# A change to a kernel

A Trainium2 kernel in raw Bass. Each change is traced through the code before it is run; then its result is given, and at the end why.

## The inputs

From the reference program:

~~~python
D_MODEL = 1024
BATCH = 1
SEQ = 256
DEPTH = 2
GRID_W = 64
CTX_LEN = 256
EPS = 1e-6
POOL_WINDOWS = (2, 4, 8, 16)
POOL_GROUPS = 4
POOL_GROUP_DIM = D_MODEL // 16
POOL_WIDTH = POOL_GROUPS * POOL_GROUP_DIM
SGU_CHUNK = 128
SGU_HEADS = 4
SGU_HEAD_DIM = D_MODEL // 16
SGU_WIDTH = SGU_HEADS * SGU_HEAD_DIM
NA_HEAD_DIM = 64
NA_HEADS = D_MODEL // 128
NA_WIDTH = NA_HEADS * NA_HEAD_DIM
NA_KH = 8
NA_KW = 16
ROPE_THETA = 10000.0
N_BRANCH = 3
D_FF = 4 * D_MODEL
P_END = POOL_WIDTH
U_END = P_END + SGU_WIDTH
VS_END = U_END + SGU_WIDTH
Q_END = VS_END + NA_WIDTH
K_END = Q_END + NA_WIDTH
V_END = K_END + NA_WIDTH
PROJ_COLS = V_END + N_BRANCH * D_MODEL
SPLIT_POINTS = (P_END, U_END, VS_END, Q_END, K_END, V_END)
N_MIXERS = 3
D_FF_2 = 4 * D_MODEL
NORM_EPS = 1e-6
ROPE_BASE = 10000.0
A_HEADS = 8
A_DQK = D_MODEL // (2 * A_HEADS)
A_DV = D_MODEL // A_HEADS
A_CHUNK = 128
A_IN = 2 * A_HEADS * A_DQK + A_HEADS * A_DV + D_MODEL + 4 * A_HEADS
SWA_HEADS = 16
def setup_inputs(seed=0):
    out = dict(first_inputs(seed))
    for name, value in second_inputs(seed + 1).items():
        if name != "x":
            out[name + "_2"] = value
    return out
def setup_inputs(seed=0):
    import zlib
    import numpy as np
    out = dict(_drawn_inputs(seed))
    spreads = {}
    factors = {'na_rpb': 7.042,
     'norm_mix_2': 6.592,
     'norm_ffn_2': 4.599,
     'mlstm_head_norm_2': 8.0,
     'swa_sink_2': 8.0,
     'final_norm_2': 2.797}
    for name, (base, spread) in spreads.items():
        noise = np.random.default_rng([zlib.crc32(name.encode()), seed]).standard_normal(out[name].shape)
        drawn = base * np.exp(spread * noise) if base else spread * noise
        out[name] = jnp.asarray(drawn.astype(out[name].dtype))
    for name, factor in factors.items():
        out[name] = (out[name] * factor).astype(out[name].dtype)
    return out
~~~

## The kernel

This version passes the check below. Parts that the changes do not touch are left out, as marked.

~~~python
from contextlib import ExitStack
import numpy as np
import concourse.bass as bass
from concourse import mybir
F32 = mybir.dt.float32
F32R = mybir.dt.float32r
ALU = mybir.AluOpType
ACT = mybir.ActivationFunctionType
AX_X = mybir.AxisListType.X
P = 128
D = 1024
KC = D // P
LAT = 256
CTX = 256
ALL = LAT + CTX
# ... lines 16 to 18 left out
GRID = 64
HD = 64
QSCALE = HD ** -0.5
RPB_H, RPB_W = 15, 31
SLOTS = 3
TILE = 2048
MH = 8
# ... lines 26 to 30 left out
V_FIN = V_N2 + 4 * KC
# ... lines 32 to 35 left out
A_ROPE, A_MASK = 768, 1280
# ... lines 37 to 42 left out
    def phase(kind, tiles=(), units=0, mods=(), per=1, every=1, skip=0, splits=0, **kw):
        ph = dict(kind=kind, norm=n["norm"], head=n["head"], x=n["x"], y=n["y"], u=n["u"], mu=n["mu"], **kw)
        mods = list(mods)
        steps = []
# ... lines 47 to 59 left out
        ph.update(steps=steps, end=n["u"])
# ... lines 61 to 69 left out
    for layer in range(4):
        block, l = layer // 2, layer % 2
# ... lines 72 to 115 left out
def build(nc, io):
    plan = make_plan()
    ctx = ExitStack()
    with ctx:
        def sb(name, shape, dtype=F32):
            return ctx.enter_context(nc.sbuf_tensor(name, shape, dtype))
        def sem(name):
            return ctx.enter_context(nc.semaphore(name))
# ... lines 124 to 136 left out
        bias = sb("bias", [P, 2, 512])
# ... lines 138 to 143 left out
        ident = sb("ident", [P, P])
# ... lines 145 to 161 left out
        PS = ctx.enter_context(nc.psum_tensor("PS", [P, 8, 512], F32))
# ... lines 163 to 178 left out
        G = scr[0:MH, :, :, :].rearrange("p a b n -> p (a b) n")
# ... lines 180 to 182 left out
        grow = bias[0:MH, :, :]
# ... lines 184 to 187 left out
        sqb = scr[:, 0, :, :]
        ssum = pt[:, 0, 0, :, :].rearrange("p b n -> p (b n)")
# ... lines 190 to 203 left out
        s_ctxld = sem("context_loaded")
# ... lines 205 to 211 left out
        s_std = sem("std_ready")
        s_nrm = sem("normed_ready")
        s_dve = sem("dve_step")
        s_act = sem("act_step")
# ... lines 216 to 222 stand in the diff
        s_prob = sem("probs_ready")
        s_tr = sem("transposed")
        s_pta = sem("probsT_by_act")
        s_ptd = sem("probsT_by_dve")
        s_pv = sem("pv_done")
        s_o = sem("attn_out_ready")
        s_y = sem("gated_branch_added")
        s_sgu = sem("sgu_normed")
        s_lnv = sem("ln_var")
        s_lns = sem("ln_std")
# ... lines 233 to 238 stand in the diff
        s_W = sem("m_weighted")
        s_rc = sem("m_denominator_ready")
        s_scaled = sem("m_forward_scaled")
        s_P = sem("m_probs_ready")
# ... lines 243 to 262 left out
        for ph in plan:
# ... lines 264 to 311 left out
        def push_mods(st):
            for key in st["mods"]:
                layer, b, half = key
# ... lines 315 to 322 left out
        for ph in plan:
# ... lines 324 to 333 left out
        release, inner = [], 0
        for ph in plan:
# ... lines 336 to 345 left out
        def wait_units(eng, n):
            for b in range(4):
                if (n - b + 3) // 4 > 0:
                    eng.wait_ge(s_free[b], (n - b + 3) // 4)
# ... lines 350 to 372 left out
        def nbias(ph, i):
            return 8 * ph["l"] + i
# ... lines 375 to 384 left out
        before = None
        for ph in plan:
# ... lines 387 to 392 left out
        def mod_vectors(key):
            layer, b, _ = key
            return 2 if layer % 2 == 0 or b < 4 else 1
        rpb = io["na_rpb"]
        block = ctx.enter_context(nc.Block())
        @block.sync
        def _(sp):
            for dst, src in ((vec[:, :], io["vec"]), (unit[:, :], io["unit"])):
                sp.dma_start(dst, src).then_inc(s_vec, 16)
            sent = [0]
            def send(upto):
                for t in range(sent[0], upto):
                    if t >= SLOTS:
                        what, count, _ = stream[t - SLOTS]
                        sp.wait_ge(s_wl if what == "split" else s_mtile, count)
# ... lines 408 to 413 stand in the diff
                             (sgub[:, :, :], io["sgub"]), (gateb[:, :], io["gateb"]),
                             (sink[:, :], io["swa_sink_2"].partition_broadcast(P)),
                             (h[:, :, 0:LAT], io["xT"].rearrange("(k p) n -> p k n", p=P))):
                sp.dma_start(dst, src).then_inc(s_const, 16)
            for ph in plan:
                kind = ph["kind"]
                if kind == "load_ctx":
                    if ph["block"] == 1:
                        sp.wait_ge(s_xl, ph["x"])
                    sp.dma_start(h[:, :, LAT:ALL], io[f"ctxT{ph['block']}"].rearrange("(k p) n -> p k n", p=P)
                                 ).then_inc(s_ctxld, 16)
                elif kind == "aux":
                    if ph["layer"] > 0:
                        wait_units(sp, ph["u"])
                    if ph["block"] == 0:
# ... lines 429 to 431 left out
                        sp.dma_start(win, io["pool_win"].rearrange("p (k g n) -> p k g n", k=2, g=4)).then_inc(s_aux, 16)
                    elif ph["l"] == 0:
                        parts = ((A_MF, 2048, io["m_mask"]),)
                    else:
# ... lines 436 to 441 stand in the diff
                    if st["s"] is not None and st["s"] + 1 in split_raw:
                        send(split_raw[st["s"] + 1] + 1)
                if kind == "mod0":
                    send(split_raw[0] + 1)
            sp.wait_ge(s_fin, 2 * KC)
            sp.dma_start(io["out"].rearrange("(k p) n -> p k n", p=P), h[:, :, 0:LAT]).then_inc(s_out, 16)
            sp.wait_ge(s_out, 16)
        AUX_LANDED = [80, 160, 176, 208]
        CONST = 112
        @block.tensor
        def _(pe):
# ... lines 453 to 456 left out
            def bank(u):
                if u >= 4:
                    pe.wait_ge(s_free[u % 4], u // 4)
                return PS[:, u % 4, :]
# ... lines 461 to 465 left out
            def fm(u, w, c, src, n, ks=range(KC), wait_input=None):
                out = bank(u)[:, 0:n]
                for k in ks:
                    if wait_input is not None:
                        pe.wait_ge(s_xl, wait_input + k + 1)
                    mm = product(out, [view8(x)[:, k, c] for x in w], [x[:, k, 0:n] for x in src],
                                 k == ks[0], k == ks[-1])
                mm.then_inc(s_unit, 1)
            def tokm(u, w, tt, wait_input=None):
                out = bank(u)[:, 0:256]
                for k in range(KC):
                    if wait_input is not None:
                        pe.wait_ge(s_xl, wait_input + k + 1)
                    mm = product(out, [x[:, k, P * tt:P * tt + P] for x in (a_h, a_l)],
                                 [view8(x)[:, k, :] for x in w], k == 0, k == KC - 1)
                mm.then_inc(s_unit, 1)
            def first_tile(st, need, token_major=False, pitch=P):
                w, n_units = tile(st), st["units"]
                outs = [bank(st["u"] + j) for j in range(n_units)]
                for k in range(KC):
                    pe.wait_ge(s_xl, need + k + 1)
                    for j in range(n_units):
                        if token_major:
                            mm = product(outs[j][:, 0:256], [x[:, k, P * j:P * j + P] for x in (a_h, a_l)],
                                         [view8(x)[:, k, :] for x in w], k == 0, k == KC - 1)
                        else:
                            mm = product(outs[j][:, 0:cols], [view8(x)[:, k, pitch * j:pitch * j + P] for x in w],
                                         [x[:, k, 0:cols] for x in (a_h, a_l)], k == 0, k == KC - 1)
                        if k == KC - 1:
                            mm.then_inc(s_unit, 1)
                mod_unit(st)
            def mod_unit(st):
# ... lines 498 to 503 left out
                for s in range(mod_vectors(st["mods"][-1])):
                    for c in range(4):
                        mm = nc.tensor.matmul(out[:, c, s:s + 1], acc[:, s, P * c:P * c + P], unit[:, 0:1],
                                              start=True, stop=True)
                mm.then_inc(s_mcsum, 1)
            PA, PM = (a_h, a_l), (m_h, m_l)
            for ph in plan:
# ... lines 511 to 518 left out
                    nc.tensor.matmul(PS[:, 4, 0:ph["width"]], ones[:, :], ssum[:, 0:ph["width"]],
                                     start=True, stop=True).then_inc(s_sqm, 1)
                elif kind == "b1_in":
                    first_tile(ph["steps"][0], ph["x"] - KC, token_major=True)
# ... lines 523 to 534 left out
                        nc.tensor.matmul(bank(u + c)[:, 0:LAT], rot[:, ph["block"], :], src,
                                         start=True, stop=True).then_inc(s_unit, 1)
                elif kind == "pool_sgu":
                    nseg = cols // LAT
                    pe.wait_ge(s_aux, AUX_LANDED[ph["layer"]])
                    for pair in range(2):
# ... lines 541 to 549 left out
                        mm.then_inc(s_unit, 1)
# ... lines 551 to 557 left out
                    pe.wait_ge(s_sgu, ph["layer"] + 1)
                    sw = aux[:, A_SGU:A_SGU + 512].rearrange("p (g n) -> p g n", g=4)
                    for pair in range(2):
# ... lines 561 to 569 left out
                        mm.then_inc(s_unit, 1)
                        u += 1
                elif kind == "ff1":
                    first_tile(ph["steps"][0], ph["x"] - KC)
# ... lines 574 to 578 left out
                elif kind == "attn":
                    wait_units(pe, u)
                    n = len(ph["heads"])
                    def scores(i):
# ... lines 583 to 589 left out
                        mm.then_inc(s_sc, 1)
                    def turn(i):
                        x = ph["head"] + i
                        nk = head_parts(ph, i)[4]
                        pe.wait_ge(s_prob, x + 1)
                        if x >= 1:
                            pe.wait_ge(s_pta, x)
                            pe.wait_ge(s_ptd, x)
                        for qt in range(2):
                            for k in range(nk // P):
                                mm = nc.tensor.transpose(PS[:, 4 + qt, P * k:P * k + P],
                                                         scr[:, x % 2, qt, P * k:P * k + P], ident[:, :])
                        mm.then_inc(s_tr, 1)
                    def values(i):
                        x = ph["head"] + i
                        _, _, v, out_base, nk, _ = head_parts(ph, i)
                        pe.wait_ge(s_pta, x + 1)
                        pe.wait_ge(s_ptd, x + 1)
                        if x >= 2:
                            pe.wait_ge(s_o, x - 1)
                        o = PS[out_base:out_base + HD, 6 + x % 2, 0:LAT]
                        for k in range(nk // P):
                            mm = nc.tensor.matmul(o, v[:, k, :], pt[:, x % 2, :, k, :],
                                                  start=(k == 0), stop=(k == nk // P - 1))
                        mm.then_inc(s_pv, 1)
# ... lines 615 to 623 left out
                elif kind == "merge":
                    pe.wait_ge(s_o, ph["head"])
# ... lines 626 to 635 left out
                elif kind == "to_h" and ph["src"] != "ff":
                    if ph["src"] == "attn":
                        pe.wait_ge(s_o, ph["head"])
                    for i, st in enumerate(ph["steps"]):
                        w = tile(st)
                        for c in range(2):
                            fm(st["u"] + c, w, slice(P * c, P * c + P), PA if ph["src"] == "a" else PM, cols,
                               wait_input=ph["x"] - KC if i == 0 and ph["src"] != "attn" else None)
                        mod_unit(st)
                elif kind == "to_h":
                    for i in range(2):
                        u = ph["steps"][8 * i + 7]["u"]
                        for kb in range(8):
# ... lines 649 to 652 left out
                            for c in range(4):
                                out = (bank(u + c) if kb == 0 else PS[:, (u + c) % 4, :])[:, 0:cols]
                                for k in range(4):
                                    mm = product(out, [view4(x)[:, k, P * c:P * c + P] for x in w],
                                                 [x[:, k, 0:cols] for x in hidden_pair(g)], kb == 0 and k == 0,
                                                 kb == 7 and k == 3)
                                if kb == 7:
                                    mm.then_inc(s_unit, 1)
                            if kb < 7:
                                mm.then_inc(s_inner, 1)
                            mod_unit(st)
                elif kind == "m_in":
                    first_tile(ph["steps"][0], ph["x"] - KC, False, MH)
                    for i, st in enumerate(ph["steps"][1:], 1):
                        w, u = tile(st), st["u"]
                        for j in range(st["units"]):
                            if 5 <= i < 9:
                                tokm(u + j, w, j)
                            else:
                                fm(u + j, w, slice(P * j, P * j + P), PA, ALL)
                        mod_unit(st)
                elif kind == "m_gates":
                    pe.wait_ge(s_gr, 1)
                    out = bank(u).rearrange("p (w t g n) -> p w t g n", w=2, t=4, g=2, n=32)
                    for what in range(2):
                        for d in range(2):
                            src = G[:, 2 * d + 1, :] if what == 0 else Bc[:, d, :]
                            for tt in range(4):
                                mm = nc.tensor.transpose(out[:, what, tt, d, 0:MH], src[:, P * tt:P * tt + P],
                                                         ident[0:MH, 0:MH])
                    mm.then_inc(s_unit, 1)
# ... lines 684 to 697 stand in the diff
                        base = HD * (hh % 2)
# ... lines 699 to 707 stand in the diff
                        for k in range(k0, 4):
# ... lines 709 to 714 stand in the diff
                        for k in range(k0, 4):
                            mm = nc.tensor.matmul(PS[:, 6 + hh % 2, P * qt:P * qt + P], mv[:, k, P * hh:P * hh + P],
                                                  pt[:, b % 2, 0, k - k0, :], start=(k == k0), stop=(k == 3))
                        mm.then_inc(s_mpv, 1)
                    def mean_square(hh):
                        pe.wait_ge(s_msq, hh + 1)
# ... lines 721 to 733 stand in the diff
                    first_tile(ph["steps"][0], ph["x"] - KC)
                    for i, st in enumerate(ph["steps"][1:], 1):
                        w, u = tile(st), st["u"]
                        for j in range(st["units"]):
                            if i == 5:
                                tokm(u + j, w, j)
                            else:
                                fm(u + j, w, slice(P * j, P * j + P), PA, ALL if i == 4 else LAT)
                        mod_unit(st)
        @block.scalar
        def _(act):
# ... lines 745 to 750 left out
            def copy_unit(u, out, src_cols, func=ACT.Copy, m=P, **kw):
                act.wait_ge(s_unit, u + 1)
                nc.scalar.activation(out, PS[0:m, u % 4, src_cols], func, **kw).then_inc(s_free[u % 4], 1)
            def round_w(n):
# ... lines 755 to 757 left out
                if n >= 2:
                    act.wait_ge(*release[n - 2])
# ... lines 760 to 765 left out
            def round_hidden(ph, g):
# ... lines 767 to 769 left out
                act.wait_ge(s_ff, 32 * ph["layer"] + 4 * (g % 8) + 4)
# ... lines 771 to 778 left out
            for ph in plan:
# ... lines 780 to 784 left out
                elif kind == "norm":
                    n0 = ph["norm"]
                    act.wait_ge(s_sqm, n0 + 1)
                    nc.scalar.activation(rs[:, 0:ph["width"]], PS[:, 4, 0:ph["width"]], ACT.Sqrt,
                                         bias=unit[:, 1:2]).then_inc(s_std, 1)
                    which, b = ph["which"], ph["block"]
                    if not ph["final"]:
                        act.wait_ge(s_mcol, mod_unit_of[ph["layer"], 6 * which + 3] + 1)
                    for k in range(KC):
                        act.wait_ge(s_nrm, KC * n0 + k + 1)
                        if ph["final"]:
                            nc.scalar.activation(h[:, k, 0:LAT], nrm[:, k % 2, 0:LAT], ACT.Copy,
                                                 scale=vec[:, V_FIN + KC * b + k:V_FIN + KC * b + k + 1]
                                                 ).then_inc(s_fin, 1)
                            continue
                        for s, c in segs(ph["width"]):
                            ins = nc.scalar.activation(a_h[:, k, c], nrm[:, k % 2, c], ACT.Identity,
                                                       bias=mod[:, ph["layer"] % 2, 24 * which + k, s:s + 1])
                        ins.then_inc(s_xh, 1)
                elif kind == "b1_in":
                    for i, st, u in steps_of(ph):
                        for j in range(st["units"]):
# ... lines 807 to 812 left out
                            elif i in (3, 4):
                                act.wait_ge(s_unit, u + j + 1)
                                nc.scalar.activation(
                                    qT[:, 2 * (i - 3) + j, 0:cols].rearrange("p (q n) -> p q n", n=P)[:, :, ::-1],
                                    PS[:, (u + j) % 4, 0:cols].rearrange("p (q n) -> p q n", n=P), ACT.Copy,
                                    scale=QSCALE).then_inc(s_free[(u + j) % 4], 1)
# ... lines 819 to 837 left out
                elif kind == "merge":
# ... lines 839 to 841 left out
                    for i, st, u in steps_of(ph):
# ... lines 843 to 854 left out
                        if i == 13:
                            act.wait_ge(*release[ph["steps"][12]["s"]])
# ... lines 857 to 861 left out
                elif kind == "attn":
                    n = len(ph["heads"])
                    def exps(i):
                        x = ph["head"] + i
                        nk = head_parts(ph, i)[4]
                        act.wait_ge(s_nm, x + 1)
                        if x >= 2:
                            act.wait_ge(s_tr, x - 1)
                        for qt in range(2):
                            if ph["block"] == 1:
                                hh = ph["heads"][i][1]
                                nc.scalar.activation(esink[:, x % 2, qt:qt + 1], sink[:, hh:hh + 1], ACT.Exp,
                                                     bias=nmax[:, x % 2, qt:qt + 1])
                            ins = nc.scalar.activation(scr[:, x % 2, qt, 0:nk], PS[:, 2 * (x % 2) + qt, 0:nk], ACT.Exp,
                                                       bias=nmax[:, x % 2, qt:qt + 1],
# ... lines 877 to 892 left out
                elif kind == "m_in":
                    for i, st, u in steps_of(ph):
                        if i == 1:
                            for d in range(2):
                                step(nc.scalar.activation(Bc[:, d, :], G[:, 2 * d + 1, :], ACT.Abs))
                                step(nc.scalar.activation(Bc[:, d, :], Bc[:, d, :], ACT.Exp, scale=-1.0))
                                nc.scalar.activation(Bc[:, d, :], Bc[:, d, :], ACT.Ln, bias=1.0).then_inc(s_ga, 1)
                        if i == 5:
                            act.wait_ge(s_gd, 1)
                            nc.scalar.activation(Bc[:, :, :], Bc[:, :, :], ACT.Exp, scale=-1.0).then_inc(s_gr, 1)
                        for j in range(st["units"]):
# ... lines 904 to 907 left out
                            elif i < 5:
                                copy_unit(u + j, (mq if i < 3 else mk)[:, 2 * ((i - 1) % 2) + j, :], slice(0, 512),
                                          scale=1.0 if i < 3 else QSCALE)
                            elif i >= 9:
                                copy_unit(u + j, sigo[:, 2 * (i - 9) + j, :], slice(0, 512), ACT.Sigmoid)
                elif kind == "m_heads":
                    def decay(b):
                        nk = ALL if b % 4 < 2 else CTX
                        act.wait_ge(s_D, b + 1)
                        nc.scalar.activation(mbuf(b)[:, :, 0:nk], mbuf(b)[:, :, 0:nk], ACT.Exp).then_inc(s_A, 1)
                    def scale(b):
                        x = mbuf(b)[:, 0, 0:ALL if b % 4 < 2 else CTX]
                        act.wait_ge(s_rc, b + 1)
                        nc.scalar.activation(x, x, ACT.Copy, scale=den[:, b % 2, 1, 0:1]).then_inc(s_scaled, 1)
                    def turned(b):
                        nk = ALL if b % 4 < 2 else CTX
                        act.wait_ge(s_mt, b + 1)
                        if b >= 2:
                            act.wait_ge(s_mpv, b - 1)
                        nc.scalar.activation(pt[:, b % 2, 0, 0:nk // P, :],
                                             PS[:, 4 + b % 2, 0:nk].rearrange("p (k n) -> p k n", n=P), ACT.Copy
                                             ).then_inc(s_mpt, 1)
                    def head_out(hh):
                        act.wait_ge(s_mpv, 4 * hh + 4)
                        nc.scalar.activation(hs[:, hh, :], PS[:, 6 + hh % 2, :], ACT.Copy).then_inc(s_mo, 1)
                    def deviation(hh):
                        act.wait_ge(s_mvar, hh + 1)
                        nc.scalar.activation(msq[:, hh, :], msq[:, hh, :], ACT.Sqrt).then_inc(s_mrs, 1)
                    def round_out(hh):
# ... lines 937 to 955 stand in the diff
                    round_out(MH - 1)
                elif kind == "s_in":
                    for i, st, u in steps_of(ph):
                        for j in range(st["units"] if i < 4 else 0):
                            copy_unit(u + j, sq_[:, 2 * i + j, :], slice(0, LAT), scale=QSCALE)
        @block.vector
        def _(dve):
# ... lines 963 to 970 left out
            def copy_unit(u, out, src_cols):
                dve.wait_ge(s_unit, u + 1)
                V.tensor_copy(out, PS[:, u % 4, src_cols]).then_inc(s_free[u % 4], 1)
            def split_w(n):
# ... lines 975 to 977 left out
                if n >= 2:
                    dve.wait_ge(*release[n - 2])
                V.tensor_tensor(w_l[:, n % 2, :], ring[:, split_raw[n] % SLOTS, :], w_h[:, n % 2, :].bitcast(F32),
                                ALU.subtract).then_inc(s_wl, 1)
            def mod_tile(key, st):
                layer, b, half = key
# ... lines 984 to 989 left out
                last = [None, None]
                for k in range(4):
                    for v in range(nv):
                        if last[v] is not None:
                            dve.wait_ge(s_dve, last[v])
# ... lines 995 to 1006 left out
            def mod_columns(st):
                if st["modu"] is None:
                    return
                layer, b, _ = st["mods"][-1]
# ... lines 1011 to 1017 left out
                if b in (3, 9):
                    which = 0 if b == 3 else 1
# ... lines 1020 to 1042 left out
            for ph in plan:
# ... lines 1044 to 1050 left out
                elif kind == "norm":
# ... lines 1052 to 1069 left out
                    for k in range(KC):
                        if ph["final"]:
                            dve.wait_ge(s_fin, KC * ph["block"] + k + 1)
# ... lines 1073 to 1142 left out
                elif kind == "attn":
# ... lines 1144 to 1146 left out
                    def rowmax(i):
# ... lines 1148 to 1163 left out
                        V.tensor_scalar(m, m, -1.0, None, ALU.mult).then_inc(s_nm, 1)
# ... lines 1165 to 1175 left out
                    def probs_t(i):
# ... lines 1177 to 1181 left out
                        V.tensor_copy(pt[:, x % 2, 1, 0:nk // P, :],
                                      PS[:, 5, 0:nk].rearrange("p (k n) -> p k n", n=P)).then_inc(s_ptd, 1)
                    def out(i):
# ... lines 1185 to 1192 left out
                        V.tensor_tensor(lo, src, hi.bitcast(F32), ALU.subtract).then_inc(s_o, 1)
# ... lines 1194 to 1225 left out
                elif kind == "to_h":
                    dve.wait_ge(s_mcol, mod_unit_of[ph["layer"], 2 * ph["gate"] + 1] + 1)
# ... lines 1228 to 1240 left out
                elif kind == "m_in":
                    def scan_rows(d):
# ... lines 1243 to 1246 left out
                        if d == 0:
                            parts = (slice(LAT, ALL), slice(0, LAT))
                            last = (slice(ALL - 1, ALL), None)
                        else:
                            parts = (slice(ALL - 1, LAT - 1, -1), slice(LAT - 1, None, -1))
                            last = (slice(LAT, LAT + 1), None)
# ... lines 1253 to 1267 left out
                    for i, st, u in steps_of(ph):
# ... lines 1269 to 1273 left out
                        for j in range(st["units"] if 5 <= i < 9 else 0):
                            copy_unit(u + j, mv[:, j, 256 * (i - 5):256 * (i - 5) + 256], slice(0, 256))
                elif kind == "m_gates":
                    wait_units(dve, u)
                    for d in range(2):
                        ins = V.tensor_copy(grow[:, d, :], G[:, 2 * d, :])
                    step(ins)
                    dve.wait_ge(s_unit, u + 1)
                    src = PS[:, u % 4, :].rearrange("p (w t g n) -> p w t g n", w=2, t=4, g=2, n=32)
                    for what in range(2):
                        for d in range(2):
                            ins = V.tensor_scalar(tm[:, what, :, :, d], src[:, what, :, d, 0:MH],
                                                  -1.0 if what == 0 else 1.0, None, ALU.mult)
# ... lines 1287 to 1289 left out
                elif kind == "m_heads":
                    dve.wait_ge(s_aux, AUX_LANDED[2])
                    mask = aux[:, A_MF:A_MF + 2048].rearrange("p (d q n) -> p d q n", d=2, q=2)
                    wait_units(dve, u)
                    def args(b, d):
                        hh, qt = b // 4, b % 4
# ... lines 1296 to 1302 stand in the diff
                                                     scalar=tm[:, 0, qt, hh, d:d + 1],
                                                     in1=mask[:, d, qt % 2, 0:nk], op0=ALU.add, op1=ALU.min)
                        if d == 1:
                            ins.then_inc(s_D, 1)
                    def variance(hh):
                        dve.wait_ge(s_mms, hh + 1)
                        V.tensor_scalar(msq[:, hh, :], PS[:, 6 + hh % 2, :], D / MDV, EPS, ALU.mult, ALU.add
                                        ).then_inc(s_mvar, 1)
                    def normed(hh):
                        r = msq[:, hh, :]
                        dve.wait_ge(s_mrs, hh + 1)
                        step(V.reciprocal(r, r))
                        V.scalar_tensor_tensor(out=hs[:, hh, :], in0=hs[:, hh, :],
# ... lines 1316 to 1351 stand in the diff
                    normed(MH - 1)
                    k = MH - 1
                    rest_x(ph["x"] + k, a_l[:, k, :], hs[:, k, :], a_h[:, k, :])
                elif kind == "s_in":
                    for i, st, u in steps_of(ph):
                        for j in range(st["units"] if i >= 4 else 0):
                            if i == 4:
                                copy_unit(u + j, sk[:, j, :], slice(0, 512))
                            else:
                                copy_unit(u + j, sv[:, j, :], slice(0, 256))
        @block.gpsimd
# ... lines 1363 to 1389 stand in the diff
                    ins.then_inc(s_sq, 1)
            def rest_hidden(ph, g):
                x0 = ph["x"]
                cols = ph["cols"]
# ... lines 1394 to 1399 left out
            def gated(hh):
                pool.wait_ge(s_hn, hh + 1)
                nc.gpsimd.tensor_tensor(hs[:, hh, :], hs[:, hh, :], sigo[:, hh, :], ALU.mult).then_inc(s_hs, 1)
            for ph in plan:
# ... lines 1404 to 1410 left out
                elif kind == "ff1":
                    for i in range(32):
                        wait_unit(pool, ph["steps"][i // 2]["u"] + i % 2)
                        x = hid[:, i, 0:cols]
                        nc.gpsimd.tensor_tensor(x, x, x, ALU.mult).then_inc(s_ff, 1)
                        if i == 27:
                            rest_hidden(ph, 0)
# ... lines 1418 to 1454 stand in the diff
                        pool.wait_ge(s_mo, hh + 1)
                        nc.gpsimd.tensor_tensor(msq[:, hh, :], hs[:, hh, :], hs[:, hh, :], ALU.mult).then_inc(s_msq, 1)
                        if hh:
                            gated(hh - 1)
                    gated(MH - 1)
_SHAPES = None
def shape_constants():
# ... lines 1462 to 1464 left out
    c["ident"] = np.eye(P, dtype=np.float32)
# ... lines 1466 to 1526 left out
def kernel(**inputs):
# ... lines 1528 to 1533 left out
    for name, x in arrays.items():
        x = np.ascontiguousarray(x)
        sent[f"in_{name}"] = x
        io[name] = nc.dram_tensor(f"in_{name}", x.shape, F32, kind="ExternalInput").ap()
    io["out"] = nc.dram_tensor("outT", (D, LAT), F32, kind="ExternalOutput").ap()
# ... lines 1539 to 1541 left out
~~~

## The check

Each version is built for the chip and then run in the instruction-level simulator with its race detector on. The run must end, and the outputs must be finite and agree with the reference within bounds. A version can fail by a data race, a semaphore race, a deadlock, NaN or inf, wrong values, a read of memory that it has not written, or a refusal by the build. The simulator fills memory that was never written with NaN and refuses most reads of bytes that still belong to an earlier tile.

## Change 1, to the kernel above

~~~diff
--- before.py
+++ after.py
@@ -216,7 +216,7 @@
         s_pool = sem("pool_step")
         s_ff = sem("hidden_ready")
         s_bias = sem("bias_ready")
-        s_biasld = sem("bias_loaded")
+        s_biasld = [sem(f"bias_loaded_{i}") for i in range(2)]
         s_sc = sem("scores_done")
         s_nm = sem("max_ready")
         s_exp = sem("exp_done")
@@ -233,6 +233,7 @@
         s_ga = sem("gate_exp")
         s_gd = sem("gate_rows_ready")
         s_gr = sem("guard_ready")
+        s_rows = sem("m_decay_rows_ready")
         s_qk = sem("m_qk_done")
         s_D = sem("m_decay_args")
         s_A = sem("m_decay_ready")
@@ -408,6 +409,14 @@
                     for put, src in stream[t][2]:
                         sp.dma_start(put(ring[:, t % SLOTS, :]), src).then_inc(s_slot[t % SLOTS], 16)
                 sent[0] = max(sent[0], upto)
+            def load_bias(ph, i):
+                hh = ph["heads"][i][1]
+                for r in range(4):
+                    off = (8 * ph["l"] + hh) * RPB_H * RPB_W + (7 - r) * RPB_W + 15 - (GRID - 1)
+                    src = bass.AP(rpb.tensor, rpb.offset + off, [[1, GRID], [RPB_W, 4], [1, GRID]])
+                    dst = bias[GRID * (1 - r % 2):GRID * (1 - r % 2) + GRID, hh % 2,
+                               LAT * (r // 2):LAT * (r // 2) + LAT]
+                    sp.dma_start(dst.rearrange("p (i c) -> p i c", i=4), src).then_inc(s_biasld[i % 2], 16)
             send(SLOTS)
             for dst, src in ((ones[:, :], io["ones"]),
                              (ident[:, :], io["ident"]), (rot[:, :, :], io["rot"]),
@@ -436,6 +445,12 @@
                         parts = ((A_ROPE, 512, io["rope2"]), (A_MASK, 512, io["swa_mask"]))
                     for off, n, src in parts:
                         sp.dma_start(aux[:, off:off + n], src).then_inc(s_aux, 16)
+                elif kind == "attn" and ph["block"] == 0:
+                    wait_units(sp, ph["u"])
+                    for i in range(8):
+                        if i >= 2:
+                            sp.wait_ge(s_nm, ph["head"] + i - 1)
+                        load_bias(ph, i)
                 for st in ph["steps"]:
                     for key in st["mods"]:
                         send(mod_raw[key] + 1)
@@ -684,14 +699,15 @@
                 elif kind == "m_heads":
                     wait_units(pe, u)
                     pe.wait_ge(s_aux, AUX_LANDED[2])
+                    def decay_rows(hh):
+                        if hh:
+                            pe.wait_ge(s_D, 4 * hh)
+                        for d in range(2):
+                            mm = nc.tensor.matmul(PS[:, d, :], ident[0:MH, hh:hh + 1].broadcast_to([MH, P]),
+                                                  grow[:, d, :], start=True, stop=True)
+                        mm.then_inc(s_rows, 1)
                     def qk(b):
                         hh, qt = b // 4, b % 4
-                        if qt == 0:
-                            if b:
-                                pe.wait_ge(s_D, b)
-                            for d in range(2):
-                                nc.tensor.matmul(PS[:, d, :], ident[0:MH, hh:hh + 1].broadcast_to([MH, P]),
-                                                 grow[:, d, :], start=True, stop=True)
                         if b >= 2:
                             pe.wait_ge(s_W, b - 1)
                         c0 = 0 if qt < 2 else LAT
@@ -699,9 +715,8 @@
                         nc.tensor.matmul(PS[:, 2 + b % 2, 0:ALL - c0],
                                          mq[base:base + HD, hh // 2, P * qt:P * qt + P],
                                          mk[base:base + HD, hh // 2, c0:ALL], start=True, stop=True).then_inc(s_qk, 1)
-                    def pv(b):
-                        hh, qt = b // 4, b % 4
-                        k0 = 0 if qt < 2 else 2
+                    def turn(b):
+                        k0 = 0 if b % 4 < 2 else 2
                         pe.wait_ge(s_P, b + 1)
                         if b >= 2:
                             pe.wait_ge(s_mpt, b - 1)
@@ -709,6 +724,9 @@
                             mm = nc.tensor.transpose(PS[:, 4 + b % 2, P * (k - k0):P * (k - k0) + P],
                                                      mbuf(b)[:, 0, P * (k - k0):P * (k - k0) + P], ident[:, :])
                         mm.then_inc(s_mt, 1)
+                    def values(b):
+                        hh, qt = b // 4, b % 4
+                        k0 = 0 if qt < 2 else 2
                         pe.wait_ge(s_mpt, b + 1)
                         if qt == 0 and hh >= 2:
                             pe.wait_ge(s_mvar, hh - 1)
@@ -721,13 +739,19 @@
                         nc.tensor.matmul(PS[:, 6 + hh % 2, :], ones[:, :], msq[:, hh, :], start=True, stop=True
                                          ).then_inc(s_mms, 1)
                     n = 4 * MH
+                    decay_rows(0)
                     qk(0)
                     qk(1)
-                    for b in range(n):
+                    for b in range(n + 1):
                         if b + 2 < n:
                             qk(b + 2)
-                        pv(b)
-                        if b % 4 == 1 and b > 4:
+                        if b < n:
+                            turn(b)
+                        if b % 4 == 1 and b + 3 < n:
+                            decay_rows((b + 3) // 4)
+                        if b >= 1:
+                            values(b - 1)
+                        if b % 4 == 3 and b > 4:
                             mean_square(b // 4 - 1)
                     mean_square(MH - 1)
                 elif kind == "s_in":
@@ -937,19 +961,20 @@
                         act.wait_ge(s_hs, hh + 1)
                         nc.scalar.activation(a_h[:, hh, :], hs[:, hh, :], ACT.Copy).then_inc(s_xh, 1)
                     n = 4 * MH
-                    for b in range(n + 1):
-                        if b < n:
-                            decay(b)
-                        if b >= 1:
-                            turned(b - 1)
-                        if b < n:
-                            scale(b)
-                            if b % 4 == 1 and b > 4:
-                                head_out(b // 4 - 1)
-                            if b % 4 == 3 and b > 4:
-                                deviation(b // 4 - 1)
-                            if b % 4 == 1 and b > 8:
-                                round_out(b // 4 - 2)
+                    decay(0)
+                    decay(1)
+                    for b in range(n):
+                        scale(b)
+                        if b + 2 < n:
+                            decay(b + 2)
+                        turned(b)
+                        if b % 4 == 1 and b > 4:
+                            head_out(b // 4 - 1)
+                        if b % 4 == 0 and b > 4:
+                            deviation(b // 4 - 2)
+                        if b % 4 == 2 and b > 8:
+                            round_out(b // 4 - 2)
+                    deviation(MH - 2)
                     head_out(MH - 1)
                     round_out(MH - 2)
                     deviation(MH - 1)
@@ -1296,7 +1321,7 @@
                         c0 = 0 if qt < 2 else LAT
                         nk = ALL - c0
                         if d == 0:
-                            dve.wait_ge(s_qk, b + 1)
+                            dve.wait_ge(s_rows, hh + 1)
                             if b >= 3:
                                 dve.wait_ge(s_mt, b - 2)
                         ins = V.scalar_tensor_tensor(out=mbuf(b)[:, d, 0:nk], in0=PS[:, d, c0:ALL],
@@ -1316,36 +1341,39 @@
                                                scalar=vec[:, V_HN + hh:V_HN + hh + 1], in1=r,
                                                op0=ALU.mult, op1=ALU.mult).then_inc(s_hn, 1)
                     n = 4 * MH
-                    args(0, 0)
-                    args(0, 1)
+                    for b in range(2):
+                        args(b, 0)
+                        args(b, 1)
                     for b in range(n):
                         hh, qt = b // 4, b % 4
                         nk = ALL if qt < 2 else CTX
                         dve.wait_ge(s_A, b + 1)
                         dn, rc = den[:, b % 2, 0, :], den[:, b % 2, 1, :]
                         x0, x1 = mbuf(b)[:, 0, 0:nk], mbuf(b)[:, 1, 0:nk]
+                        dve.wait_ge(s_qk, b + 1)
                         for d, x in enumerate((x0, x1)):
                             ins = V.tensor_tensor_reduce(x, x, PS[:, 2 + b % 2, 0:nk], 1.0, 0.0, ALU.mult, ALU.add,
                                                          dn[:, d:d + 1])
                         ins.then_inc(s_W, 1)
-                        if b + 1 < n:
-                            args(b + 1, 0)
+                        if b + 2 < n:
+                            args(b + 2, 0)
                         dve.wait_ge(s_W, b + 1)
                         step(V.scalar_tensor_tensor(out=rc, in0=dn, scalar=-1.0, in1=dn, op0=ALU.mult, op1=ALU.max))
                         step(V.tensor_tensor(rc, rc, tm[:, 1, qt, hh, :], ALU.max))
                         V.reciprocal(rc, rc).then_inc(s_rc, 1)
-                        if b + 1 < n:
-                            args(b + 1, 1)
+                        if b + 2 < n:
+                            args(b + 2, 1)
                         dve.wait_ge(s_scaled, b + 1)
                         V.scalar_tensor_tensor(out=x0, in0=x1, scalar=rc[:, 1:2], in1=x0, op0=ALU.mult, op1=ALU.add
                                                ).then_inc(s_P, 1)
-                        if b > 4 and b % 4 == 2:
+                        if b > 4 and b % 4 == 3:
                             variance(b // 4 - 1)
-                        if b > 4 and b % 4 == 3:
-                            normed(b // 4 - 1)
-                        if b > 8 and b % 4 == 2:
+                        if b > 4 and b % 4 == 1 and b > 8:
+                            normed(b // 4 - 2)
+                        if b > 8 and b % 4 == 3:
                             k = b // 4 - 2
                             rest_x(ph["x"] + k, a_l[:, k, :], hs[:, k, :], a_h[:, k, :])
+                    normed(MH - 2)
                     k = MH - 2
                     rest_x(ph["x"] + k, a_l[:, k, :], hs[:, k, :], a_h[:, k, :])
                     variance(MH - 1)
@@ -1363,27 +1391,27 @@
         def _(pool):
             pool.wait_ge(s_const, CONST)
             steps = [0]
-            nb = [0]
             squared = []
             def square(ph, k):
-                if k == 0 and ph["which"] == 0 and ph["l"] == 0:
-                    pool.wait_ge(s_ctxld, 16 * (ph["block"] + 1))
                 if ph["which"] == 0 and ph["l"] == 0:
                     if ph["block"] == 1:
                         pool.wait_ge(s_fin, k + 1)
+                    elif k == 0:
+                        pool.wait_ge(s_ctxld, 16)
                 else:
                     wait_unit(pool, ph["hunits"][k])
-                w = ph["width"]
-                x = h[:, k, 0:w]
+                add_square(k, slice(0, LAT if ph["layer"] == 2 and ph["which"] == 0 else ph["width"]), k == KC - 1)
+            def add_square(k, c, last):
+                x = h[:, k, c]
                 if k == 0:
                     steps[0] += 1
-                    nc.gpsimd.tensor_tensor(ssum[:, 0:w], x, x, ALU.mult).then_inc(s_pool, 1)
+                    nc.gpsimd.tensor_tensor(ssum[:, c], x, x, ALU.mult).then_inc(s_pool, 1)
                     return
                 steps[0] += 1
-                nc.gpsimd.tensor_tensor(sqb[:, k % 2, 0:w], x, x, ALU.mult).then_inc(s_pool, 1)
+                nc.gpsimd.tensor_tensor(sqb[:, k % 2, c], x, x, ALU.mult).then_inc(s_pool, 1)
                 pool.wait_ge(s_pool, steps[0])
-                ins = nc.gpsimd.tensor_tensor(ssum[:, 0:w], ssum[:, 0:w], sqb[:, k % 2, 0:w], ALU.add)
-                if k < KC - 1:
+                ins = nc.gpsimd.tensor_tensor(ssum[:, c], ssum[:, c], sqb[:, k % 2, c], ALU.add)
+                if not last:
                     steps[0] += 1
                     ins.then_inc(s_pool, 1)
                 else:
@@ -1418,37 +1446,23 @@
                 elif kind == "to_h" and ph["src"] == "ff":
                     for g in range(1, 16):
                         rest_hidden(ph, g)
+                        if ph["layer"] == 1 and g < 9:
+                            if g == 1:
+                                pool.wait_ge(s_ctxld, 32)
+                                pool.wait_ge(*release[ph["steps"][0]["s"]])
+                            add_square(g - 1, slice(LAT, ALL), False)
                         if 10 <= g < 14:
                             square(plan[plan.index(ph) + 1 if ph["layer"] % 2 else plan.index(ph) + 2], g - 10)
                             squared.append(g - 10)
                 elif kind == "attn":
-                    n = len(ph["heads"])
-                    def load_bias(i):
-                        hh = ph["heads"][i][1]
-                        x = ph["head"] + i
-                        if i >= 2:
-                            pool.wait_ge(s_nm, x - 1)
-                        for r in range(4):
-                            off = (8 * ph["l"] + hh) * RPB_H * RPB_W + (7 - r) * RPB_W + 15 - (GRID - 1)
-                            src = bass.AP(rpb.tensor, rpb.offset + off, [[1, GRID], [RPB_W, 4], [1, GRID]])
-                            dst = bias[GRID * (1 - r % 2):GRID * (1 - r % 2) + GRID, hh % 2,
-                                       LAT * (r // 2):LAT * (r // 2) + LAT]
-                            pool.dma_start(dst.rearrange("p (i c) -> p i c", i=4), src).then_inc(s_biasld, 16)
-                            nb[0] += 16
                     def mask_bias(i):
                         hh = ph["heads"][i][1]
-                        pool.wait_ge(s_biasld, nb[0])
+                        pool.wait_ge(s_biasld[i % 2], 64 * (nbias(ph, i) // 2 + 1))
                         b = bias[:, hh % 2, :]
                         nc.gpsimd.tensor_tensor(b, b, aux[:, A_MASK:A_MASK + 512], ALU.add).then_inc(s_bias, 1)
                     if ph["block"] == 0:
                         pool.wait_ge(s_aux, AUX_LANDED[ph["layer"]])
-                        wait_units(pool, u)
-                        load_bias(0)
-                        mask_bias(0)
-                        load_bias(1)
-                        mask_bias(1)
-                        for i in range(2, 8):
-                            load_bias(i)
+                        for i in range(8):
                             mask_bias(i)
                 elif kind == "m_heads":
                     for hh in range(MH):
~~~

### Trace

1. The hunks in order.
   - `s_biasld` becomes two semaphores, and `s_rows` is new.
   - The sync queue gains `load_bias` (into `bias`, +16 four times on `s_biasld[i % 2]`) and an `attn` branch for block 0.
   - PE `m_heads`: `decay_rows` (banks 0, 1), `qk` (2, 3), `turn` (4, 5), `values` (6, 7), with `values` one trip behind.
   - ACT `m_heads`: `decay` runs two blocks ahead; `deviation` and `round_out` move.
   - DVE `m_heads`: `args` runs two blocks ahead, the wait on `s_qk` moves, and `variance`, `normed` and `rest_x` move.
   - Pool: `square` is split into `add_square`; the context half of `ssum` is summed during layer 1's `to_h`; the bias loads leave Pool.

2. Bias counts. Each load adds 4×16 = 64. Pool waits for `64 * (nbias(ph, i) // 2 + 1)`. Layer l=0: i=0 and i=1 give 64 on their own semaphore, i=2 gives 128, i=7 gives 256. Layer l=1: i=0 gives 64·5 = 320, i=7 gives 512. Can a later load fill an earlier count? Load i waits `s_nm >= head+i-1`, so row max i-2 is done, and that needed `mask_bias(i-2)`, which had waited for its full 64. At most one load is in flight per semaphore. As the Trainium skill's DMA page says, only the full increment proves that the data landed, and every wait here is for a full total.

3. Bias reuse. The removed waits were `wait_units(pool, u)` and the Pool wait on `s_nm`; both now stand on sync. At l=1, loads 0 and 1 have only `wait_units(sp, ph["u"])`. The merge waits `s_o` for the heads and yields units, so layer 0's row maxima are finished. `grow` aliases `bias` only in the mLSTM layer, after block 0. The source and destination access patterns are the old ones; it is a plain fp32 copy, which a sync-issued DMA may do.

4. Could the sync queue deadlock in `attn`? It now stalls until `s_nm` reaches head+6, before any send of that phase's steps. Heads need q, k, v from units already made, the bias, and PSUM banks 0 to 7, all of which attention occupies (scores 0-3, turns 4-5, values 6-7). No printed attention line consumes a ring tile. PE lines 615 to 623 and the plan are left out; nothing printed closes a cycle.

5. PE trips. Prologue: `decay_rows(0)`, `qk(0)`, `qk(1)`. Trip 0: `qk(2)` waits `s_W >= 1`, then `turn(0)`. Trip 1: `qk(3)`, `turn(1)`, `decay_rows(1)` waiting `s_D >= 4`, `values(0)`. DVE issues `args(3, 1)` in its trip 1, before P(1), which `turn(1)` awaits, so `s_D` is already 4. Rows 1 to 7 come at trips 1, 5, …, 25; at 29, 32 < 32 fails. Trip 32 runs only `values(31)`.

6. Are banks 0 and 1 overwritten while read? `args(4hh-1, 1)` is the last reader and carries the `s_D` increment. The next reader, `args(4hh, 0)`, waits `s_rows >= hh+1`. Bank 2+b%2: `qk(b+2)` waits `s_W >= b+1`, and DVE waits `s_qk >= b+1` before its reduce. Bank 4+b%2: `turn(b)` waits `s_mpt >= b-1`. All three pairs are ordered.

7. `mbuf` depth. `args(b+2, 0)` waits `s_mt >= b`, that is `turn(b-1)`. With the three-deep rotation this wait implies, the reused buffer is b-1, while b and b+1 stay live. The turn itself followed `s_P`, so ACT's scale and DVE's reads of that buffer are over. The body of `mbuf` is left out.

8. Cycle test at a middle trip, b=8. DVE waits `s_A` 9 (ACT trip 6) and `s_qk` 9 (PE trip 6). `args(10, 0)` wants `turn(7)`, which needs P(7). DVE then wants `s_scaled` 9; ACT reaches `scale(8)` after `turned(7)`, needing `turn(7)` and `values(5)`. ACT's `decay(10)` needs `args(10, 1)`, issued before DVE waits for `s_scaled`. `turn(8)` needs P(8). No edge points forward.

9. Statistics. `head_out(0)` is at ACT 5, with `values(3)` at PE 4. Pool squares; `mean_square(0)` is at PE 7; `variance(0)` ends DVE 7; `deviation(0)` is at ACT 8; `normed(0)` at DVE 9; `gated(0)` follows the square of head 1 (`head_out(1)`, ACT 9); `round_out(0)` is at ACT 10; `rest_x` 0 at DVE 11. Bank 6 is rewritten by `values(8)` at PE 9 after `s_mvar >= 1`. Every producer is earlier.

10. The tail. `variance(6)` is at DVE 31 with `mean_square(6)` at PE 31. ACT then runs `deviation(6)`, `head_out(7)` (needs `values(31)`), `round_out(6)`. Pool reaches `gated(6)` only after squaring head 7, which `head_out(7)` permits; DVE's `normed(6)` needs only `deviation(6)`. Then comes head 7. Indices run 0 to 7 once each on every engine.

11. `den[:, b % 2]` at b+2: scale b was awaited through `s_scaled`, and P(b) precedes on DVE with semaphore waits between. `pt[:, b % 2]`: `turned(b)` waits `s_mpv >= b-1`, so `values(b-2)` is done. Nothing loose there.

12. Pool squares. In layer 1, g=1..8 gives k=0..7 on columns 256:512 of `ssum` and `sqb`. Each add increments `s_pool`, and the next add waits for `steps[0]`; `last` is False, so `s_sq` is not disturbed. Final-norm squares start at g=10 and use columns 0:256, disjoint. Layer 2 squares only 0:LAT and its matmul reads the full width; both halves are written.

13. Is the wait `s_ctxld >= 32` at g=1 able to hang? If sync issued the second context load only after this `to_h`, Pool would stop the hidden rests and PE would stop. The load waits `s_xl >= ph["x"]`, the mark of finished normalised inputs, which fits a place just after layer 1's norm, where the context columns are last read. The plan lines are left out and undecided. `release[steps[0]]` needs only group 0, whose rest ran during `ff1`, so that wait is safe.

14. Does anything overwrite `ssum` 256:512 before layer 2's norm? Printed users of `pt` are attention and mLSTM, both outside that span. `hidden_pair` is left out.

15. Forecast: no fault follows from the printed lines. The riskiest new access is `add_square` on the early context, held by `pool.wait_ge(s_ctxld, 32)`; its remaining danger is a deadlock from the unseen position of the load. In `m_heads`, the riskiest is `args(b+2)`, closed by `dve.wait_ge(s_mt, b - 2)` in its own index. A pass is expected.

Verdict before the run: it passes the check (chance of passing: 78 in 100).

### Result

The version passed the check.

## Why change 1 passed

A near version failed with a semaphore race:

~~~text
SemaphoreRace: Pool (I-21288) waits for semaphore $132 bias_loaded >= 64, which can be met by SP (I-122) (incremented it to 16), SP (I-123) (incremented it to 32), SP (I-124) (incremented it to 48), SP (I-125) (incremented it to 64) and also by SP (I-126) (incremented it to 80), SP (I-127) (incremented it to 96), SP (I-128) (incremented it to 112), SP (I-129) (incremented it to 128): on hardware the wait may pass after either.
~~~

From that version to this one:

~~~diff
--- before.py
+++ after.py
@@ -217,5 +217,5 @@
         s_ff = sem("hidden_ready")
         s_bias = sem("bias_ready")
-        s_biasld = sem("bias_loaded")
+        s_biasld = [sem(f"bias_loaded_{i}") for i in range(2)]
         s_sc = sem("scores_done")
         s_nm = sem("max_ready")
@@ -417,5 +417,5 @@
                     dst = bias[GRID * (1 - r % 2):GRID * (1 - r % 2) + GRID, hh % 2,
                                LAT * (r // 2):LAT * (r // 2) + LAT]
-                    sp.dma_start(dst.rearrange("p (i c) -> p i c", i=4), src).then_inc(s_biasld, 16)
+                    sp.dma_start(dst.rearrange("p (i c) -> p i c", i=4), src).then_inc(s_biasld[i % 2], 16)
             send(SLOTS)
             for dst, src in ((ones[:, :], io["ones"]),
@@ -1458,5 +1458,5 @@
                     def mask_bias(i):
                         hh = ph["heads"][i][1]
-                        pool.wait_ge(s_biasld, 64 * (nbias(ph, i) + 1))
+                        pool.wait_ge(s_biasld[i % 2], 64 * (nbias(ph, i) // 2 + 1))
                         b = bias[:, hh % 2, :]
                         nc.gpsimd.tensor_tensor(b, b, aux[:, A_MASK:A_MASK + 512], ALU.add).then_inc(s_bias, 1)
~~~

The change lets the sync queue start two bias loads at once: `if i >= 2:` leaves `load_bias` 0 and 1 without an `s_nm` wait. Each load is four DMAs of 16, so 64.

The near version counted both loads on one semaphore. Its message shows the result: the Pool wait `bias_loaded >= 64` can be met by SP I-122 to I-125 and also by I-126 to I-129, likely loads 0 and 1. `mask_bias(0)` could therefore read bytes that had not landed.

Here `.then_inc(s_biasld[i % 2], 16)` gives each half of `bias` its own count, and `64 * (nbias(ph, i) // 2 + 1)` is that semaphore's full total. Load 2 returns to semaphore 0 only after `sp.wait_ge(s_nm, ph["head"] + i - 1)`, which puts the row maximum of head 0 before it. That maximum presumably needed `mask_bias(0)`; the row-maximum lines are left out.

The rule is in the message and in the Trainium skill's DMA page, which asks for one semaphore per in-flight slot because DMAs sharing one can fill each other's count.

In the kernel before the change one semaphore was enough: Pool ran `mask_bias(i)`, waiting for the whole `nb[0]`, before it issued the next load.

On a chip. No chip run of this version is shown, and a pass in the simulator leaves that open.

The trace in hindsight. The forecast was right. Step 2 decided it: it recounts 64 per load, 256 and 512 as the last totals, and shows one load at most in flight per semaphore, which is the near version's fault closed. Steps 4, 7, 13 and 14 rest on left-out lines: the plan, `mbuf`, `release`, `hidden_pair`. Step 2 also assumes the unseen row-maximum wait on the masked bias. The result settles step 13's doubt: the context load does come early enough for `pool.wait_ge(s_ctxld, 32)`. It also settles step 4's doubt about the sync queue stalling in attention, in the simulator. Step 15 ranked `add_square` and `args(b+2)` as riskiest, while the near run failed at the bias count.

To carry over. When DMA issue moves to another queue and its loads may run ahead of the consumer, count how many loads can be in flight on one semaphore, and check that every increment a wait does not count is ordered after that wait or after the increments that it counts.
